# A change to a kernel

A Trainium2 kernel in Tile. Each change is traced through the code before it is run; then its result is given, and at the end why.

## The inputs

From the reference program:

~~~python
D_MODEL = 2048
BATCH = 1
SEQ = 256
DEPTH = 1
D_SSM = D_MODEL // 2
D_ATTN = D_MODEL // 2
D_MIX = D_SSM + D_ATTN
SSM_GROUP = 16
N_SSM_GROUPS = D_SSM // SSM_GROUP
SSM_STATE = 64
DT_MIN = 1e-3
DT_MAX = 1e-1
HEAD_DIM = 128
N_HEADS = D_ATTN // HEAD_DIM
N_KV = 2
HPG = N_HEADS // N_KV
CMP_LEN = 32
CMP_STRIDE = 16
CMP_HIDDEN = 256
SLC_LEN = 64
SLC_TOPK = 16
WINDOW = 512
Q_BLOCK = 128
N_BRANCH = 3
N_BUCKETS = 32
MAX_DISTANCE = 1024
PEER_HEADS = 8
PEER_NKEYS = 128
PEER_EXPERTS = PEER_NKEYS * PEER_NKEYS
PEER_DKEY = 256
PEER_TOPK = 16
PEER_CHUNK = 128
KV_COLS = N_BRANCH * 2 * N_KV * HEAD_DIM
GATE_COLS = N_BRANCH * N_HEADS
D_IN = D_SSM + D_ATTN + KV_COLS + GATE_COLS
N_ADA = 6
EPS = 1e-6
NEG = -1e30
FORCED = 1e6
_first_inputs = first_inputs
_narrow_inputs = first_inputs
CHUNK = 64
D_A = 768
K_A = 31
POOL_WINDOWS = (2, 4, 8, 16)
N_POOL_GROUPS = 4
POOL_GROUP = 128
D_B = N_POOL_GROUPS * POOL_GROUP
D_C = 768
K_C = 3
D_IN_2 = 2 * D_A + D_B + 3 * D_C
def setup_inputs(seed=0):
    out = dict(first_inputs(seed))
    for name, value in second_inputs(seed + 1).items():
        if name != "x":
            out[name + "_2"] = value
    return out
def setup_inputs(seed=0):
    import zlib
    import numpy as np
    out = dict(_drawn_inputs(seed))
    spreads = {}
    factors = {}
    for name, (base, spread) in spreads.items():
        noise = np.random.default_rng([zlib.crc32(name.encode()), seed]).standard_normal(out[name].shape)
        drawn = base * np.exp(spread * noise) if base else spread * noise
        out[name] = __import__('jax').numpy.asarray(drawn.astype(out[name].dtype))
    for name, factor in factors.items():
        out[name] = (out[name] * factor).astype(out[name].dtype)
    return out
~~~

## The kernel

This version passes the check below. Parts that the changes do not touch are left out, as marked.

~~~python
from collections import deque
from contextlib import ExitStack
import concourse.bass as bass
from concourse import mybir
F32 = mybir.dt.float32
F32R = mybir.dt.float32r
BF16 = mybir.dt.bfloat16
I32 = mybir.dt.int32
U32 = mybir.dt.uint32
AF = mybir.ActivationFunctionType
OP = mybir.AluOpType
AX = mybir.AxisListType
PSUM = bass.MemoryType.PSUM
DRAM = bass.MemoryType.DRAM
L = 256
D = 2048
KD = 16
EPS = 1e-6
NEG = -1e30
LOG2E = 1.4426950408889634
LN2_HI = 0.693359375
LN2_LO = -2.12194440e-4
MAGIC = 12582912.0
GE = 8
PE_ADA = [4, 5, 6, 7, 0, 1, 2, 3, 8, 9, 10, 11]
DVE_ADA = list(range(48, 96))
NRAW, NW, NADR, NGT = 4, 3, 2, 18
GATE_COST = 3.6
SLOW = ([1] * 9, [0] * 4, [0] * 6 + [1] * 2, [2] * 4, [1] * 16)
PEER_PUMP, MIX_PUMP = (2.6, 3.6, 3.6), (1.8, 1.8, 2.0, 1.8)
VEC = {}
_at = 0
for _name, _n in (
    ("b_ada", 96), ("norm1", 16), ("norm2", 16), ("beta", 16), ("b_glu", 8), ("final", 16),
    ("g_mix", 16), ("b_gate", 48), ("b_glu2", 12), ("w_dw_a", 186), ("b_dw_a", 6), ("ln_g", 6),
    ("ln_b", 6), ("pool_scale", 4), ("w_dw_c", 18), ("g_mlp", 16), ("g_final", 16),
    ("pe_k", 32), ("pe_v", 32), ("ssm_d", 32),
):
    VEC[_name] = (_at, _n)
    _at += _n
NVEC = _at
CON = {}
_at = 0
for _name, _n in (
    ("ident", 128), ("iota", 128), ("valid", 30), ("decay", 64), ("invcnt", 64), ("rows32", 32),
    ("spread", 128), ("shift", 512), ("flip", 128), ("onehot", 384), ("fan", 256),
):
    CON[_name] = (_at, _n)
    _at += _n
NCON, NCON2 = CON["spread"][0], CON["flip"][0]
def program(tc, I, out):
    nc = tc.nc
    V, S, G, T = nc.vector, nc.scalar, nc.gpsimd, nc.tensor
    with ExitStack() as top:
        body(top, tc, nc, V, S, G, T, I, out)
def body(top, tc, nc, V, S, G, T, I, out):
    def pool(name, space=None, stack=top):
        kw = {} if space is None else {"space": space}
        if space != DRAM:
            kw["reuse_waits"] = "tile"
        return stack.enter_context(tc.tile_pool(name=name, bufs=1, **kw))
    cp = pool("cp")
    wp = pool("wp")
    hp = pool("hp")
    start_stack = ExitStack()
    banks = [start_stack.enter_context(tc.tile_pool(name="ps0", bufs=1, space=PSUM, reuse_waits="tile"))]
    dr = pool("dr", DRAM)
    uid = [0]
    def tl(p, shape, dt=F32, tag=None, bufs=1):
        uid[0] += 1
        return p.tile(shape, dt, name=f"{tag}_{uid[0]}", tag=tag, bufs=bufs)
    def mm_bank():
        return tl(banks[0], [128, 512], F32, "mm", 3)
    def aux_bank():
        return tl(banks[0], [128, 512], F32, "aux", 3 if len(banks) > 1 else 2)
    def acc_bank():
        return tl(banks[0], [128, 512], F32, "acc", 2)
    par = tl(cp, [128, 3, 32], F32, "par")
    nc.sync.dma_start(par, I["ssm_par"])
    con = tl(cp, [128, NCON], F32, "con")
    nc.sync.dma_start(con, I["con"][:, :NCON])
    vec = tl(cp, [128, NVEC], F32, "vec")
    nc.sync.dma_start(vec, I["vec"])
    def C(name):
        a, n = CON[name]
        return con[:, a:a + n]
    def VC(name):
        a, n = VEC[name]
        return vec[:, a:a + n]
    ident = C("ident")
    ones = tl(cp, [128, 128], F32, "ones")
    V.memset(ones, 1.0)
    todo = deque()
    fill = deque()
    purse = [0.0]
    slow = deque()
    def pump(us=2.8, nslow=1):
        if fill:
            fill.popleft()()
        purse[0] = min(purse[0] + us, 6.0)
        while todo and purse[0] > 0:
            cost, fn = todo.popleft()
            with tc.issue_after(last_split[0]):
                fn()
            purse[0] -= cost
        for _ in range(nslow):
            if slow:
                slow.popleft()()
    def flush(queue):
        while queue:
            fn = queue.popleft()
            (fn[1] if queue is todo else fn)()
    last_load, last_split = [None], [None]
    def ins_of(i):
        return getattr(i, "ins", i)
    def load_behind(dst, src):
        if last_load[0] is None:
            nc.sync.dma_start(dst, src)
        else:
            with tc.issue_after(ins_of(last_load[0])):
                nc.sync.dma_start(dst, src)
    def load_half(src):
        r = tl(wp, [128, 1024], F32, "raw", NRAW)
        last_load[0] = nc.sync.dma_start(r, src)
        wh = tl(wp, [128, 1024], F32R, "wh", NW)
        wl = tl(wp, [128, 1024], F32R, "wl", NW)
        S.activation(wh, r, AF.Copy)
        last_split[0] = ins_of(V.tensor_tensor(wl, r, wh.bitcast(F32), op=OP.subtract))
        return wh, wl
    def load_w(src):
        return [load_half(src[:, i * 1024:(i + 1) * 1024]) for i in range(2)]
    adp = [None]
    def big_raw():
        return tl(adp[0][0], [128, 2048], F32, "adr", adp[0][1])
    def block(halves, b):
        wh, wl = halves[b // 8]
        o = (b % 8) * 128
        return wh[:, o:o + 128], wl[:, o:o + 128]
    def mm3(p, w, x, st, sp):
        T.matmul(p, w[0], x[0], start=st, stop=False)
        T.matmul(p, w[0], x[1], start=False, stop=False)
        T.matmul(p, w[1], x[0], start=False, stop=sp)
    class Pair:
        def __init__(self, p, n, tag, bufs):
            self.h = [tl(p, [128, 8, L], F32R, tag, bufs) for _ in range((n + 7) // 8)]
            self.l = [tl(p, [128, 8, L], F32R, tag, bufs) for _ in range((n + 7) // 8)]
        def __getitem__(self, k):
            return self.h[k // 8][:, k % 8], self.l[k // 8][:, k % 8]
    def split(dst, src, eng=None):
        S.activation(dst[0], src, AF.Copy)
        V.tensor_tensor(dst[1], src, dst[0].bitcast(F32), op=OP.subtract)
    def gemm_tile(halves, blocks, x, ks=None):
        p = mm_bank()[:, :L]
        ks = list(range(len(blocks))) if ks is None else ks
        for i, (b, k) in enumerate(zip(blocks, ks)):
            mm3(p, block(halves, b), x[k], i == 0, i == len(blocks) - 1)
        return p
    def row_sum(acc):
        p = aux_bank()[:, :L]
        T.matmul(p, ones, acc, start=True, stop=True)
        return p
    def token_sum(acc):
        p = aux_bank()[:, :2]
        for i in range(2):
            T.matmul(p[:, i:i + 1], acc[:, 128 * i:128 * i + 128], ones[:, 0:1], start=True, stop=True)
        return p
    def small():
        return tl(cp, [128, 2], F32, "nsm", 12)
    def rsqrt_tok(m):
        y, t = small(), small()
        S.activation(y, m, AF.Sqrt)
        V.reciprocal(y, y)
        V.tensor_tensor(t, y, y, op=OP.mult)
        V.tensor_tensor(t, t, m, op=OP.mult)
        V.tensor_scalar(t, t, -0.5, 1.5, op0=OP.mult, op1=OP.add)
        V.tensor_tensor(y, y, t, op=OP.mult)
        return y
    def rstd_tok(p, n):
        m = small()
        V.tensor_scalar(m, p, 1.0 / n, EPS, op0=OP.mult, op1=OP.add)
        return rsqrt_tok(m)
    def spread_tok(y, turned=False):
        dg = tl(cp, [128, 2, 128], F32, "diag", 1)
        V.tensor_tensor(dg, ident.unsqueeze(1).to_broadcast([128, 2, 128]), y.unsqueeze(2).to_broadcast([128, 2, 128]),
                        op=OP.mult)
        p = aux_bank()[:, :L]
        T.matmul(p.rearrange("p (c j) -> p j c", j=4) if turned else p, ones, dg.rearrange("p i t -> p (i t)"),
                 start=True, stop=True)
        r = tl(cp, [128, L], F32, "nrm", 3)
        S.activation(r, p, AF.Copy)
        return r
    def rstd_of(acc, n, turned=False):
        return spread_tok(rstd_tok(token_sum(acc), n), turned)
    class SumSq:
        def __init__(self, scp):
            self.acc = tl(scp, [128, L], F32, "ssq", 2)
            self.scp = scp
            self.n = 0
        def add(self, src, scale=1.0, eng=V):
            if self.n == 0:
                S.activation(self.acc, src, AF.Square, scale=scale)
            else:
                t = tl(self.scp, [128, L], F32, "sqt", 2)
                S.activation(t, src, AF.Square, scale=scale)
                eng.tensor_tensor(self.acc, self.acc, t, op=OP.add)
            self.n += 1
    def scaled_pair(dst, src, gain, rstd, shift, scp):
        t = tl(scp, [128, L], F32, "hft", 2)
        V.scalar_tensor_tensor(t, src, gain, rstd, op0=OP.mult, op1=OP.mult)
        S.activation(dst[0], t, AF.Identity, bias=shift)
        V.scalar_tensor_tensor(dst[1], t, shift, dst[0].bitcast(F32), op0=OP.add, op1=OP.subtract)
    def gained(dst, src, gain):
        S.activation(dst[0], src, AF.Copy, scale=gain)
        V.scalar_tensor_tensor(dst[1], src, gain, dst[0].bitcast(F32), op0=OP.mult, op1=OP.subtract)
    b1 = ExitStack()
# ... lines 216 to 219 left out
    def xtile():
        return tl(cp, [128, 8, L], F32, "b8", 3)
    craw = tl(cp, [128, 16], F32, "craw")
    nc.sync.dma_start(craw, I["c_fm"])
    csig = tl(cp, [128, 16], F32, "csig")
    S.activation(csig, craw, AF.Sigmoid)
# ... lines 226 to 230 left out
    def early_raw():
        n = turn[0] = turn[0] + 1
        if n % 4 == 3:
            return [xtile().rearrange("p a b -> p (a b)")]
        if n % 4 == 0:
            return [tl(kp, [128, 1024], F32, "t4", 2) for _ in range(2)]
        return [big_raw()]
    def ada_parts(b, early=False):
# ... lines 239 to 257 left out
        return [lambda c=c: part(c) for c in range(4)]
    def ada_block(b, early=True):
        for fn in ada_parts(b, early):
            fn()
    def cb_make():
        cb = xtile().rearrange("p a b -> p (a b)")
        nc.sync.dma_start(cb, I["c"].to_broadcast([128, D]))
        sg = big_raw()
        S.activation(sg, cb, AF.Sigmoid)
        V.tensor_tensor(cb, cb, sg, op=OP.mult)
        return cb
    def ada_tile(j):
        raw = big_raw()
        load_behind(raw, I["w_ada_dve"][DVE_ADA.index(j)])
        V.scalar_tensor_tensor(raw, raw, 1.0, cb, op0=OP.mult, op1=OP.mult, accum_out=ada[:, j:j + 1])
    xs = [xtile() for _ in range(2)]
# ... lines 274 to 303 left out
        for i, (wh, wl) in enumerate(halves):
# ... lines 305 to 322 left out
    def smx(n, dt=F32):
        return tl(sp_, [128, n], dt, f"sm{n}", {32: 24, 64: 8, 96: 16}[n])
    def sm():
        return smx(32)
    lr, li, ld = par[:, 0], par[:, 1], par[:, 2]
    def tt(o, a, b, op):
        V.tensor_tensor(o, a, b, op=op)
        return o
    def expo(x, n_=32):
        def sm(dt=F32):
            return smx(n_, dt)
        t = sm()
        V.tensor_scalar(t, x, -87.0, 88.0, op0=OP.max, op1=OP.min)
        n = sm()
        V.tensor_scalar(n, t, LOG2E, MAGIC, op0=OP.mult, op1=OP.add)
# ... lines 338 to 345 left out
        V.tensor_scalar(n, n, 127.0, 8388608.0, op0=OP.add, op1=OP.mult)
        ni = sm(I32)
        V.tensor_copy(ni, n)
        V.scalar_tensor_tensor(q, q, 1.0, ni.bitcast(F32), op0=OP.add, op1=OP.mult)
        return q
    def sincos(x, n_):
        def sm(dt=F32):
            return smx(n_, dt)
        n = sm()
        V.tensor_scalar(n, x, 0.6366197723675814, MAGIC, op0=OP.mult, op1=OP.add)
# ... lines 356 to 363 left out
        V.tensor_single_scalar(q1, q, 1, op=OP.bitwise_and)
        q2 = sm(I32)
        V.tensor_scalar(q2, q, 1, 1, op0=OP.arith_shift_right, op1=OP.bitwise_and)
        qx = sm(I32)
        V.tensor_tensor(qx, q1, q2, op=OP.bitwise_xor)
# ... lines 369 to 374 left out
        V.scalar_tensor_tensor(s, s, 1.0, r, op0=OP.add, op1=OP.mult)
# ... lines 376 to 380 left out
        V.tensor_scalar(c, c, 1.0, None, op0=OP.add)
# ... lines 382 to 395 left out
    def cmul(ore, oim, are, aim, bre, bim, t1, t2, minus=None, eng=V):
        eng.tensor_tensor(t1, are, bre, op=OP.mult)
        eng.tensor_tensor(t2, aim, bim, op=OP.mult)
        eng.tensor_tensor(ore, t1, t2, op=OP.subtract)
        eng.tensor_tensor(t1, are if minus is None else minus, bim, op=OP.mult)
        eng.tensor_tensor(t2, aim, bre, op=OP.mult)
        eng.tensor_tensor(oim, t1, t2, op=OP.add if minus is None else OP.subtract)
    def ssm_params():
# ... lines 404 to 421 left out
        t1, t2 = sm(), sm()
# ... lines 423 to 445 left out
        for lev in range(2):
            P_ = ph[:, lev]
# ... lines 448 to 487 left out
        pw = aux_bank().rearrange("p (r x) -> p r x", r=2)
        T.matmul(pw.rearrange("p r x -> p (r x)"), spread[0:8], w8.rearrange("p r x -> p (r x)"), start=True, stop=True)
        t1, t2 = (tl(pt_, [128, L], F32, "pt", 2) for _ in range(2))
        cmul(bop[:, 0], bop[:, 1], pw[:, 0], pw[:, 1], bw[:, 0], bw[:, 1], t1, t2)
        def a_(r):
            return apow[:, r, :, q0:q0 + 4].rearrange("p k i -> p i k").unsqueeze(3).to_broadcast([128, 4, 5, 16])
        def c_(r):
            return cst[:, r].unsqueeze(2).to_broadcast([128, 4, 5, 16])
# ... lines 496 to 498 left out
        def w_(r):
            return wt[:, 3, r, q0:q0 + 4].unsqueeze(2).to_broadcast([128, 4, 16])
# ... lines 501 to 508 left out
    FULL = list(range(16))
    z8 = xtile()
# ... lines 511 to 513 left out
    def t1k():
        return tl(sp_, [128, L], F32, "t1", 9)
    def by_row(d, q):
        return d[q].rearrange("j h i c -> (h i) j c")
    def ssm_store_u(t, p):
        u = t1k().rearrange("p (j c) -> p j c", j=4)
        S.activation(u, p.rearrange("p (c j) -> p j c", j=4), AF.Copy)
        for q in range(2):
            nc.scalar.dma_start(by_row(udr[t], q), u[64 * q:64 * q + 64])
        nc.gpsimd.dma_start(bias[:, t], udr[t].rearrange("q j h i c -> (q j h) (i c)"))
# ... lines 524 to 552 left out
        def ph_(lev, r):
            p = ph[:, lev, r, q0:q0 + 4]
            return (p.unsqueeze(2) if lev == 0 else p.unsqueeze(3)).to_broadcast([128, 4, 8, 8])
        def v8(x):
            return x.rearrange("p (i a b) -> p i a b", i=4, a=8)
# ... lines 558 to 573 left out
        st = sts[t % len(sts)]
        def c63(x):
            return x.rearrange("p (i c) -> p i c", i=4)[:, :, 0:63]
# ... lines 577 to 587 left out
        up, kop, cop, st = mid.pop(t)
        py = aux_bank()[:, :L].rearrange("p (i c) -> p i c", i=4)
# ... lines 590 to 650 left out
    def compress(s):
        got = {}
        def part(c):
# ... lines 654 to 687 left out
            else:
                q = aux_bank()[:, :256].rearrange("p (g d) -> p g d", g=2)
                for g in range(2):
                    for m in range(2):
                        T.matmul(q[:, g], hid[:, m, 128 * g:128 * g + 128], w2[:, 1, m], start=(m == 0), stop=(m == 1))
                S.activation(vc, q, AF.Copy)
        return [lambda c=c: part(c) for c in range(4)]
    fill.extend(compress(0) + compress(1))
    gate = tl(ap_, [128, 2, 32], F32, "gate")
    p = aux_bank()[:, :64].rearrange("p (i g) -> p i g", i=2)
    for i in range(2):
        T.transpose(p[:, i], gsig[:, i * 128:(i + 1) * 128], ident[:32, :32])
    V.tensor_copy(gate, p)
    def relative():
        rb = tl(ap_, [33, 8], F32, "rb")
        V.memset(rb, NEG)
        nc.sync.dma_start(rb[0:32], I["rel_bias"])
        p = aux_bank()[:8, :384]
        T.matmul(p, rb, con2[:33, 128:512], start=True, stop=True)
        rv = tl(ap_, [8, 384], F32, "rv")
        V.tensor_copy(rv, p)
        rdr = tl(dr, [8, 384], F32, "rdr")
        nc.sync.dma_start(rdr, rv)
        for hh in range(8):
            hk = tl(ap_, [128, L], F32, "t1", 8)
            nc.sync.dma_start(hk, bass.AP(tensor=rdr.tensor, offset=rdr.offset + hh * 384, ap=[[1, 128], [1, L]]))
            p = aux_bank()[:, :L]
            T.matmul(p, con2[:, 0:128], hk, start=True, stop=True)
            S.activation(bias[:, hh], p, AF.Copy)
    vsw = tl(ap_, [128, 2, 512], F32, "vsw")
    for f in range(4):
        vt = tl(ap_, [128, L], F32, "t1", 8)
        S.activation(vt, gemm_tile(load_w(win[17 + f]), FULL, h1), AF.Copy)
        p = aux_bank()[:, :L].rearrange("p (i d) -> p i d", i=2)
        for i in range(2):
            T.transpose(p[:, i], vt[:, 128 * i:128 * i + 128], ident)
# ... lines 724 to 730 left out
    def q_tile(f):
        qy[f] = tl(ap_, [128, L], F32, "qy", 11)
        S.activation(qy[f], gemm_tile(load_w(win[9 + f]), FULL, h1), AF.Copy, scale=128.0 ** -0.5)
        pump(0, SLOW[2][f])
    def compressed(g):
        p2 = aux_bank()[:, :256].rearrange("p (i t) -> p i t", i=2)
        for i in range(2):
            nk = 7 if i == 0 else 15
            p = aux_bank()[:, :64].rearrange("p (h n) -> p h n", h=4)
            for hd in range(4):
                T.matmul(p[:, hd, :15], qy[4 * g + hd][:, i * 128:(i + 1) * 128], kc[:, g, 0:15], start=True, stop=True)
            lc = tl(ap_, [128, 4, 16], F32, "lc", 2)
            lv = lc[:, :, :nk]
            V.tensor_tensor(lv, p[:, :, :nk], bias[:, 4 * g:4 * g + 4, 31 + 128 * (1 - i):256:16], op=OP.add)
            mx = tl(ap_, [128, 4], F32, "mx8", 4)
            V.tensor_reduce(mx, lv, axis=AX.X, op=OP.max)
            V.tensor_tensor(lv, lv, mx.unsqueeze(2).to_broadcast([128, 4, nk]), op=OP.subtract)
            S.activation(lv, lv, AF.Exp)
            sm4 = tl(ap_, [128, 4], F32, "mx8", 4)
# ... lines 750 to 753 left out
            G.memset(pc, 0.0)
            V.tensor_tensor(lv, lv, C("valid")[:, 15 * i:15 * i + nk].unsqueeze(1).to_broadcast([128, 4, nk]), op=OP.mult)
            V.tensor_tensor(pc[:, :, :nk], lv, sm4.unsqueeze(2).to_broadcast([128, 4, nk]), op=OP.mult)
            T.transpose(p2[:, i], pc.rearrange("p h n -> p (h n)"), ident)
        S.activation(ptc[:, g].rearrange("p (i t) -> p i t", i=2), p2, AF.Copy)
# ... lines 759 to 761 left out
    def attend_a(hd):
        soft[hd] = []
        for i in range(2):
            n = 128 * (i + 1)
            p = aux_bank()[:, :2 * n].rearrange("p (b s) -> p b s", b=2)
            T.matmul(p, qy[hd][:, i * 128:(i + 1) * 128], ksw[:, hd // 4, :, :n], start=True, stop=True)
            lg = tl(ap_, [128, 2, n], F32, f"lg{i}", 3)
            bsl = bias[:, hd, 128 * (1 - i):256]
            V.tensor_tensor(lg, p, bsl.unsqueeze(1).to_broadcast([128, 2, n]), op=OP.add)
            mx = tl(ap_, [128, 2], F32, "mx2", 8)
            V.tensor_reduce(mx, lg, axis=AX.X, op=OP.max, negate=True)
            sm2 = tl(ap_, [128, 2], F32, "mx2", 8)
            for b in range(2):
# ... lines 775 to 777 left out
            for b in range(2):
                S.activation(lg[:, b], lg[:, b], AF.Copy, scale=sm2[:, b:b + 1])
            soft[hd].append(lg)
    def attend_b(hd):
        g = hd // 4
        pts = []
        for i, lg in enumerate(soft.pop(hd)):
            pt = aux_bank()[:, :256 * (i + 1)].rearrange("p (b s t) -> p b s t", b=2, t=128)
            for b in range(2):
                for s in range(i + 1):
                    T.transpose(pt[:, b, s], lg[:, b, s * 128:(s + 1) * 128], ident)
            pts_ = tl(ap_, [128, 2, i + 1, 128], F32, f"pts{i}", 2)
            S.activation(pts_, pt, AF.Copy)
            pts.append(pts_)
        po = acc_bank()[:, :L]
        r = 32 * (hd % 4)
        T.matmul(po, vc[r:r + 32, g], ptc[r:r + 32, g], start=True, stop=False)
        for i in range(2):
            for b in range(2):
                for s in range(i + 1):
                    T.matmul(po[:, i * 128:(i + 1) * 128], vsw[:, s, b * 256 + g * 128:b * 256 + g * 128 + 128],
                             pts[i][:, b, s], start=False, stop=(i == 1 and b == 1 and s == 1))
        ss_a.add(po)
        mixed[8 + hd] = tl(ap_, [128, L], F32R, "qy", 11), ql[hd // 4][:, hd % 4]
        gained(mixed[8 + hd], po, VC("beta")[:, 8 + hd:9 + hd])
    q_tile(0)
    q_tile(1)
# ... lines 805 to 814 left out
    compressed(1)
    zp = Pair(hp, 8, "hp", 4)
    for t in range(8):
        split(zp[t], z8[:, t])
    ss_s = SumSq(norm)
    zm = Pair(hp, 8, "hp", 4)
    for c in range(4):
        hv = load_w(I["w_glu"][c])
        for f in range(2):
# ... lines 824 to 827 left out
            o = tl(ap_, [128, L], F32, "t1", 8)
            V.tensor_tensor(o, z8[:, t], sg, op=OP.mult)
            ss_s.add(o)
            mixed[t] = zm[t]
            gained([v.rearrange("p (c j) -> p j c", j=4) for v in zm[t]], o.rearrange("p (j c) -> p j c", j=4),
                   VC("beta")[:, t:t + 1])
        if c == 0:
# ... lines 835 to 843 left out
    V.tensor_tensor(g1, ada[:, 32:48], VC("b_ada")[:, 32:48], op=OP.add)
    xs = [xtile() for _ in range(2)]
    for i in range(2):
        nc.sync.dma_start(xs[i], I["x"][:, i * 8:(i + 1) * 8, :])
    ss2 = SumSq(norm)
    def out_tile(d):
        hv = load_w(I["w_out"][d])
        p = mm_bank().rearrange("p (s t) -> p s t", s=2)
        for s in (1, 0):
            for k in range(8 * s, 8 * s + 8):
                mm3(p[:, s], block(hv, k), mixed[k], k == 8 * s, k == 8 * s + 7)
        return p
    ahead = deque([out_tile(0)])
    rs = [None, rstd_of(ss_a.acc, 1024)]
    for d in range(16):
        if d < 15:
            ahead.append(out_tile(d + 1))
        if d == 0:
            rs[0] = rstd_of(ss_s.acc, 1024, True)
        p = ahead.popleft()
        xt = xs[d // 8][:, d % 8]
        t1, t2 = tl(ap_, [128, L], F32, "t1", 8), tl(ap_, [128, L], F32, "t1", 8)
        V.tensor_tensor(t1, p[:, 1], rs[1], op=OP.mult)
        V.tensor_tensor(t2, p[:, 0], rs[0], op=OP.mult)
        G.tensor_tensor(t1, t1, t2, op=OP.add)
        V.scalar_tensor_tensor(xt, t1, g1[:, d:d + 1], xt, op0=OP.mult, op1=OP.add)
        ss2.add(xt, eng=G if d < 15 else V)
        pump(0, SLOW[4][d])
    flush(slow)
    gain2 = tl(cp, [128, 16], F32, "gain2")
    V.tensor_tensor(gain2, ada[:, 64:80], VC("b_ada")[:, 64:80], op=OP.add)
    V.scalar_tensor_tensor(gain2, gain2, 1.0, VC("norm2"), op0=OP.add, op1=OP.mult)
    sh2 = tl(cp, [128, 16], F32, "sh2")
    V.tensor_tensor(sh2, ada[:, 48:64], VC("b_ada")[:, 48:64], op=OP.add)
    rstd2 = rstd_of(ss2.acc, D)
    b1.close()
    pp = ExitStack()
    pe = pool("pe", stack=pp)
    xdr = tl(dr, [128, 16, L], F32, "xdr")
    for i in range(2):
        nc.sync.dma_start(xdr[:, 8 * i:8 * i + 8], xs[i])
    h2 = Pair(hp, 16, "hp", 4)
    for k in range(KD):
        scaled_pair(h2[k], xs[k // 8][:, k % 8], gain2[:, k:k + 1], rstd2, sh2[:, k:k + 1], norm)
    acts = {}
    eslot = tl(pe, [128, 3, L], F32, "eslot")
    se_stack = ExitStack()
    se_ = pool("sel", stack=se_stack)
    keys = tl(se_, [128, 2, 128], F32, "keys")
    nc.sync.dma_start(keys, I["peer_keys"])
    iota = C("iota")
    iota16 = tl(se_, [128, 16], BF16, "iota16")
    V.tensor_copy(iota16, iota[:, 0:16])
    v12 = [tl(se_, [128, 8, 2, 16], F32, "v12", 2) for _ in range(2)]
    i12 = [tl(se_, [128, 8, 2, 16], U32, "i12", 2) for _ in range(2)]
    sv = [tl(se_, [128, 8, 16], F32, "sv", 2) for _ in range(2)]
    si = [tl(se_, [128, 8, 16], U32, "si", 2) for _ in range(2)]
    def top16(vals, idx, src, n):
        V.max(vals[:, 0:8], src)
        V.max_index(idx[:, 0:8], vals[:, 0:8], src)
        rest = tl(se_, [128, 128], F32, "rest", 2)[:, :n]
        V.match_replace(rest, vals[:, 0:8], src, -3.0e38)
        V.max(vals[:, 8:16], rest)
        V.max_index(idx[:, 8:16], vals[:, 8:16], rest)
    def select(hd, q1, q2):
        for i in range(2):
            p = aux_bank()[:, :256]
            T.matmul(p[:, 0:128], q1[:, i * 128:(i + 1) * 128], keys[:, 0], start=True, stop=True)
            T.matmul(p[:, 128:256], q2[:, i * 128:(i + 1) * 128], keys[:, 1], start=True, stop=True)
            sc = tl(se_, [128, 2, 128], F32, "sc", 2)
            S.activation(sc.rearrange("p a b -> p (a b)"), p, AF.Copy)
            for a in range(2):
                yield
                top16(v12[i][:, hd, a], i12[i][:, hd, a], sc[:, a], 128)
            yield
            cand = tl(se_, [128, 88], F32, "cand", 2)
            for r0, nr, w, at in ((0, 1, 16, 0), (1, 3, 8, 16), (4, 12, 4, 40)):
                V.tensor_tensor(cand[:, at:at + nr * w].rearrange("p (r c) -> p r c", r=nr),
                                v12[i][:, hd, 0, r0:r0 + nr].unsqueeze(2).to_broadcast([128, nr, w]),
                                v12[i][:, hd, 1, 0:w].unsqueeze(1).to_broadcast([128, nr, w]), op=OP.add)
            top16(sv[i][:, hd], si[i][:, hd], cand, 88)
            yield
    esel = [tl(se_, [128, 3, 128], F32, "esel", 2) for _ in range(2)]
    def slots(i, h0, nh):
        n = 16 * nh
        heads = slice(h0, h0 + nh)
        es = esel[i][:, :, 16 * h0:16 * h0 + n]
        pos = si[i][:, heads].rearrange("p h s -> p (h s)")
        sh = tl(se_, [128, 3, n], U32, "sh", 1)
        V.tensor_single_scalar(sh[:, 0], pos, 3, op=OP.logical_shift_right)
        V.tensor_single_scalar(sh[:, 1], pos, 2, op=OP.logical_shift_right)
# ... lines 935 to 939 left out
        V.scalar_tensor_tensor(r, f[:, 0], -1.0, r, op0=OP.add, op1=OP.max)
        V.tensor_scalar(u, r, 4.0, 24.0, op0=OP.mult, op1=OP.add)
        V.tensor_scalar(w, r, 8.0, 8.0, op0=OP.mult, op1=OP.add)
        V.tensor_tensor(u, u, w, op=OP.min)
        V.scalar_tensor_tensor(u, r, 16.0, u, op0=OP.mult, op1=OP.min)
        yield
        rc = tl(se_, [128, 2, n], BF16, "rc", 1)
        V.tensor_copy(rc[:, 0], r)
        V.tensor_tensor(rc[:, 1], f[:, 2], u, op=OP.subtract)
        num = tl(se_, [128, nh, 2, 16], BF16, "num", 1)
        V.tensor_copy(num, i12[i][:, heads])
        for a in range(2):
            yield
            hot = tl(se_, [128, n, 16], BF16, "hot", 1)
            V.tensor_tensor(hot, rc[:, a].unsqueeze(2).to_broadcast([128, n, 16]),
                            iota16.unsqueeze(1).to_broadcast([128, n, 16]), op=OP.is_equal)
            h4 = hot.rearrange("p (h s) r -> p h s r", h=nh)
            V.tensor_tensor(h4, h4, num[:, :, a].unsqueeze(2).to_broadcast([128, nh, 16, 16]), op=OP.mult)
            yield
            for m in (8, 4, 2):
                V.tensor_tensor(hot[:, :, 0:m], hot[:, :, 0:m], hot[:, :, m:2 * m], op=OP.add)
            V.tensor_tensor(es[:, a], hot[:, :, 0], hot[:, :, 1], op=OP.add)
        yield
        e = sv[i][:, heads]
        top = tl(se_, [128, nh], F32, "first", 1)
        V.tensor_copy(top, e[:, :, 0])
        V.tensor_tensor(e, e, top.unsqueeze(2).to_broadcast([128, nh, 16]), op=OP.subtract)
        S.activation(e, e, AF.Exp)
        se = tl(se_, [128, nh], F32, "se", 1)
        V.tensor_reduce(se, e, axis=AX.X, op=OP.add)
        V.reciprocal(se, se)
        V.tensor_tensor(es[:, 2].rearrange("p (h s) -> p h s", h=nh), e, se.unsqueeze(2).to_broadcast([128, nh, 16]), op=OP.mult)
        yield
        if h0 + nh < 8:
            return
        p = aux_bank()[:, :384].rearrange("p (a t) -> p a t", a=3)
        for a in range(3):
            T.transpose(p[:, a], esel[i][:, a], ident)
        S.activation(eslot[:, :, i * 128:(i + 1) * 128], p, AF.Copy)
    def in_pieces(run, n, cost):
        for _ in range(n):
            todo.append((cost, lambda: next(run, None)))
    NG = 128 // GE
    gdr = tl(dr, [16, 128, 128, 16], F32, "gdr")
    gst = {}
    AHEAD = 6
    def up_tile(g, e):
        if e == 0:
            acts[g] = tl(pe, [128, GE, L], F32, "act", AHEAD)
        p = gemm_tile(load_w(I["peer_u"][g * GE + e]), FULL, h2)
        S.activation(acts[g][:, e], p, AF.Gelu_apprx_tanh)
    def gate_tokens(b):
        if b % 2 == 0:
            gst[0] = tl(ga, [128, 128, 16], F32, "gst", 2)
        st = gst[0]
        io = iota.unsqueeze(1).to_broadcast([128, 4, 128])
        for q in range(2):
            t = 8 * b + 4 * q
            def fan(col):
                return col[:, t:t + 4].unsqueeze(2).to_broadcast([128, 4, 128])
            oh2 = tl(ga, [128, 4, 128], F32R, "oh2", 2)
            oh1 = tl(ga, [128, 4, 128], F32, "oh1", 2)
            row = tl(ga, [128, 4, 2, 128], F32R, "row", 2)
            V.tensor_tensor(oh1, io, fan(eslot[:, 0]), op=OP.is_equal)
            V.tensor_tensor(oh2, io, fan(eslot[:, 1]), op=OP.is_equal)
            for j in range(4):
                S.activation(row[:, j, 0], oh1[:, j], AF.Copy, scale=gh[:, t + j:t + j + 1].bitcast(F32))
            G.tensor_tensor(row[:, :, 1], oh1, fan(gl), op=OP.mult)
            for i in range(2):
                p = aux_bank().rearrange("p (t a e) -> p t a e", t=2, a=2)
                for j in range(2):
                    T.matmul(p[:, j].rearrange("p a e -> p (a e)"), oh2[:, 2 * i + j],
                             row[:, 2 * i + j].rearrange("p a e -> p (a e)"), start=True, stop=True)
                at = (t + 2 * i) % 16
                o = st[:, :, at:at + 2].rearrange("p e t -> p t e")
                S.activation(o, p[:, :, 0], AF.Copy)
                V.tensor_tensor(o, p[:, :, 1], o, op=OP.add)
        if b % 2:
            nc.sync.dma_start(gdr[b // 2], st)
    def weigh(g):
        gt = tl(pw, [128, 16, GE, 16], F32, "p8", 4)
        nc.sync.dma_start(gt, gdr[:, :, g * GE:(g + 1) * GE, :].rearrange("b p e t -> p b e t"))
        a = acts.pop(g)
        w = Pair(pw, GE, "p8", 4)
        for q in range(4):
            sl = slice(q * GE // 4, (q + 1) * GE // 4)
            V.tensor_tensor(a[:, sl].rearrange("p e (b t) -> p e b t", t=16), a[:, sl].rearrange("p e (b t) -> p e b t", t=16),
                            gt[:, :, sl].rearrange("p b e t -> p e b t"), op=OP.mult)
            S.activation(w.h[0][:, sl], a[:, sl], AF.Copy)
            V.tensor_tensor(w.l[0][:, sl], a[:, sl], w.h[0][:, sl].bitcast(F32), op=OP.subtract)
        return w
    def down(src, w, d_done):
        for dp in range(8):
            hv = load_w(src[dp])
            for f in range(2):
                p = gemm_tile(hv, list(range(8 * f, 8 * f + 8)), w)
                d_done(2 * dp + f, p)
    ups = deque((g, e) for g in range(NG) for e in range(GE))
    for hd in range(8):
        qs = []
        for a in range(2):
            q = tl(se_, [128, L], F32, "pq", 4)
            S.activation(q, gemm_tile(load_w(I["peer_w_q"][2 * hd + a]), FULL, h2), AF.Copy)
            qs.append(q)
            pump(PEER_PUMP[0])
        in_pieces(select(hd, *qs), 8, 0.9)
        if hd >= 2:
            up_tile(*ups.popleft())
            pump(PEER_PUMP[0])
        if hd % 4 == 3:
            for i in range(2):
                in_pieces(slots(i, hd - 3, 4), 8, 0.9)
    while todo:
        up_tile(*ups.popleft())
        pump(PEER_PUMP[1])
    se_stack.close()
    ga_stack = ExitStack()
    ga = pool("gates", stack=ga_stack)
    gh, gl = tl(ga, [128, L], F32R, "gh"), tl(ga, [128, L], F32, "gl")
    S.activation(gh, eslot[:, 2], AF.Copy)
    V.tensor_tensor(gl, eslot[:, 2], gh.bitcast(F32), op=OP.subtract)
    for b in range(32):
        todo.append((GATE_COST, lambda b=b: gate_tokens(b)))
    while todo:
        up_tile(*ups.popleft())
        pump(PEER_PUMP[2])
    ga_stack.close()
    pw = pool("pw", stack=pp)
    while len(ups) > (NG - AHEAD) * GE:
        up_tile(*ups.popleft())
    ss3, ss4 = SumSq(norm), SumSq(norm)
    gmix = tl(cp, [128, 16], F32, "gmix")
    V.tensor_tensor(gmix, VC("final"), VC("g_mix"), op=OP.mult)
    last = {}
    def moe_done(d, p):
        xt = xs[d // 8][:, d % 8]
        if g == 0:
            S.activation(xt, p, AF.Copy)
            return
        if g < NG - 1:
            V.tensor_tensor(xt, p, xt, op=OP.add)
            if g == NG - 2:
                V.scalar_tensor_tensor(xt, xt, g2[:, d:d + 1], last["x"][d // 8][:, d % 8], op0=OP.mult, op1=OP.add)
            return
        V.scalar_tensor_tensor(xt, p, g2[:, d:d + 1], xt, op0=OP.mult, op1=OP.add)
        eng = G if d < 14 else V
        ss3.add(xt, eng=eng)
        ss4.add(xt, scale=VC("final")[:, d:d + 1], eng=eng)
        gained(last["h"][d], xt, gmix[:, d:d + 1])
    adp[0] = pw, 1
    g2 = tl(cp, [128, 16], F32, "g2")
    for g in range(NG):
        w = weigh(g)
        if 1 <= g <= 8:
            for j in range(2):
                ada_tile(78 + 2 * g + j)
        if g == NG - 2:
            V.tensor_tensor(g2, ada[:, 80:96], VC("b_ada")[:, 80:96], op=OP.add)
            last["x"] = [tl(pe, [128, 8, L], F32, "act", AHEAD) for _ in range(2)]
            for i in range(2):
                nc.sync.dma_start(last["x"][i], xdr[:, 8 * i:8 * i + 8])
        if g == NG - 1:
            h = last["h"] = Pair(hp, 16, "hp", 4)
        down(I["peer_v"][g], w, moe_done)
        for e in range(GE):
            if ups:
                up_tile(*ups.popleft())
    p3 = token_sum(ss3.acc)
    m4 = small()
    V.tensor_scalar(m4, p3, EPS / D, EPS * EPS, op0=OP.mult, op1=OP.add)
    V.scalar_tensor_tensor(m4, token_sum(ss4.acc), 1.0 / D, m4, op0=OP.mult, op1=OP.add)
    rab = spread_tok(rsqrt_tok(m4))
    ra = spread_tok(rstd_tok(p3, D))
    pp.close()
    p2_ = ExitStack()
    b2 = pool("b2", stack=p2_)
    abc = Pair(b2, 16, "B8", 4)
    early_stack = ExitStack()
    b2e = pool("b2e", stack=early_stack)
    def u1():
        return tl(b2e, [128, L], F32, "u1", 8)
    def later(cost, fn, *a, **kw):
        todo.append((cost, lambda: fn(*a, **kw)))
    r2 = tl(b2e, [128, L], F32, "r2")
    V.tensor_tensor(r2, rab, rab, op=OP.mult)
    def rescale(k):
        xt = xs[k // 8][:, k % 8]
        V.scalar_tensor_tensor(xt, xt, VC("final")[:, k:k + 1], ra, op0=OP.mult, op1=OP.mult)
    w_in2 = I["w_in2"]
    ua = tl(b2e, [128, 6, 30 + L], F32, "ua")
    V.memset(ua[:, :, 0:30], 0.0)
    va = tl(b2e, [128, 6, L], F32, "va")
    mu = tl(b2e, [128, L], F32, "mu")
    wa = VC("w_dw_a").rearrange("p (i k) -> p i k", i=6)
    def conv_a(i):
        def first():
            V.tensor_scalar(va[:, i], ua[:, i, 0:L], wa[:, i, 0:1], VC("b_dw_a")[:, i:i + 1], op0=OP.mult, op1=OP.add)
        def tap(k):
            V.scalar_tensor_tensor(va[:, i], ua[:, i, k:k + L], wa[:, i, k:k + 1], va[:, i], op0=OP.mult, op1=OP.add)
        def total():
            if i == 0:
                V.tensor_copy(mu, va[:, 0])
            else:
                V.tensor_tensor(mu, mu, va[:, i], op=OP.add)
        later(0.4, first)
        for k in range(1, 31):
            later(0.35, tap, k)
        later(0.35, total)
    for i in range(6):
        pa = gemm_tile(load_w(w_in2[2 * i]), FULL, h)
        ta = u1()
        V.tensor_tensor(ta, pa, rab, op=OP.mult)
        pump(MIX_PUMP[0])
        pg = gemm_tile(load_w(w_in2[2 * i + 1]), FULL, h)
        sg = u1()
        V.tensor_tensor(sg, pg, rab, op=OP.mult)
        S.activation(sg, sg, AF.Sigmoid, bias=VC("b_glu2")[:, 6 + i:7 + i])
        V.scalar_tensor_tensor(ua[:, i, 30:], ta, VC("b_glu2")[:, i:i + 1], sg, op0=OP.add, op1=OP.mult)
        pump(MIX_PUMP[0])
        conv_a(i)
    for k in range(KD):
# ... lines 1161 to 1163 left out
    for i in range(6):
        gc = u1()
        S.activation(gc, gemm_tile(load_w(w_in2[12 + 2 * i]), FULL, h), AF.Copy)
        pump(MIX_PUMP[1])
        px = gemm_tile(load_w(w_in2[13 + 2 * i]), FULL, h)
        cin = tl(b2e, [128, 2 + L], F32, "cin", 2)
        V.memset(cin[:, 0:2], 0.0)
        V.tensor_tensor(gc, px, gc, op=OP.mult)
# ... lines 1172 to 1176 left out
        V.tensor_tensor(co, co, rab, op=OP.mult)
        convs.append(co)
        pump(MIX_PUMP[1] - 0.8)
    for i in range(6):
        t = u1()
        V.tensor_tensor(t, gemm_tile(load_w(w_in2[24 + i]), FULL, h), convs[i], op=OP.mult)
        split(abc[10 + i], t)
        pump(MIX_PUMP[0])
    wg = tl(b2e, [128, 4, 128], F32, "wg")
    nc.sync.dma_start(wg, I["w_pool"])
    def pooled(g, zb):
        w = 2 << g
# ... lines 1189 to 1198 left out
        V.tensor_tensor(po[:, 0:16], po[:, 0:16], zb[:, 0:16], op=OP.subtract)
        p = aux_bank()[:, :L]
        T.matmul(p, wg[:, g], po, start=True, stop=True)
        t = u1()
        S.activation(t, p, AF.Copy, scale=VC("pool_scale")[:, g:g + 1])
        split(abc[6 + g], t)
    for g in range(4):
        zb = u1()
        V.tensor_tensor(zb, gemm_tile(load_w(w_in2[30 + g]), FULL, h), rab, op=OP.mult)
        pump(MIX_PUMP[3])
        todo.appendleft((2.5, lambda g=g, zb=zb: pooled(g, zb)))
    ln = {}
    def ln_mean():
        ln["mean"] = tl(b2e, [128, L], F32, "mu2")
        S.activation(ln["mean"], row_sum(mu), AF.Copy, scale=1.0 / 768)
        ln["ss"] = SumSq(norm)
    def ln_center(i):
        V.tensor_tensor(va[:, i], va[:, i], ln["mean"], op=OP.subtract)
        ln["ss"].add(va[:, i])
    def ln_rstd():
        ln["r"] = rstd_of(ln["ss"].acc, 768)
    def ln_silu(i):
        t = u1()
        V.scalar_tensor_tensor(t, va[:, i], VC("ln_g")[:, i:i + 1], ln["r"], op0=OP.mult, op1=OP.mult)
        sg = u1()
        S.activation(sg, t, AF.Sigmoid, bias=VC("ln_b")[:, i:i + 1])
        V.scalar_tensor_tensor(t, t, VC("ln_b")[:, i:i + 1], sg, op0=OP.add, op1=OP.mult)
        split(abc[i], t)
# ... lines 1227 to 1234 left out
    def gate_row(d):
        gates[d] = []
        for b in range(3):
            gt = tl(b2, [128, L], F32, "gt", NGT)
            V.tensor_tensor(gt, gemm_tile(load_w(I["w_gate"][3 * d + b]), FULL, h), rab, op=OP.mult)
            S.activation(gt, gt, AF.Sigmoid, bias=VC("b_gate")[:, 16 * b + d:16 * b + d + 1])
            gates[d].append(gt)
            if todo:
                pump(MIX_PUMP[2])
    def merge(d):
        if not branch:
            early_stack.close()
            branch["merged"] = Pair(pool("b2l", stack=p2_), 16, "mg", 4)
        hv = load_w(I["w_abc"][d])
        gts = gates.pop(d)
        for b, (lo, hi) in enumerate(((0, 6), (6, 10), (10, 16))):
            bl = list(range(lo, hi))
            p = gemm_tile(hv, bl, abc, ks=bl)
            V.tensor_tensor(gts[b], p, gts[b], op=OP.mult)
        V.tensor_tensor(gts[0], gts[0], gts[1], op=OP.add)
        V.tensor_tensor(gts[0], gts[0], gts[2], op=OP.add)
        split(branch["merged"][d], gts[0])
    at = 0
    for d in range(16):
        gate_row(d)
        if len(gates) * 3 + 3 > NGT:
            flush(todo)
        for _ in range(2):
            if not todo and at <= d:
                merge(at)
                at += 1
    while at < 16:
        merge(at)
        at += 1
    merged = branch["merged"]
    ss5 = SumSq(norm)
    hm = Pair(hp, 16, "hp", 4)
    for d in range(16):
        p = gemm_tile(load_w(I["w_o"][d]), FULL, merged)
        xt = xs[d // 8][:, d % 8]
        V.tensor_tensor(xt, p, xt, op=OP.add)
        ss5.add(xt)
        gained(hm[d], xt, VC("g_mlp")[:, d:d + 1])
    r5 = rstd_of(ss5.acc, D)
    p2_.close()
# ... lines 1280 to 1283 left out
    def mlp_up(g):
        hid[g] = Pair(ml, 8, "hid", 6)
        for e in range(8):
            p = gemm_tile(load_w(I["w_up"][8 * g + e]), FULL, hm)
            t = tl(ml, [128, L], F32, "m1", 4)
            V.tensor_tensor(t, p, r5, op=OP.mult)
            V.scalar_tensor_tensor(t, t, 0.0, t, op0=OP.max, op1=OP.mult)
            split(hid[g][e], t)
    mlp_up(0)
    for g in range(8):
        if g + 1 < 8:
            mlp_up(g + 1)
        def mlp_done(d, p, last=(g == 7)):
            xt = xs[d // 8][:, d % 8]
            V.tensor_tensor(xt, p, xt, op=OP.add)
            if last:
                ss6.add(xt)
                S.activation(xt, xt, AF.Copy, scale=VC("g_final")[:, d:d + 1])
        down(I["w_down"][g], hid.pop(g), mlp_done)
    r6 = rstd_of(ss6.acc, D)
    for d in range(16):
        xt = xs[d // 8][:, d % 8]
# ... lines 1306 to 1309 left out
def _fm(w, blocks=None):
    import numpy as np
    k, f = w.shape
    return np.ascontiguousarray(w.reshape(k // 128, 128, f // 128, 128).transpose(2, 1, 0, 3)).reshape(f // 128, 128, k)
def _cols(v):
    return v.reshape(-1, 128).T
def _spread(w, axis):
    import numpy as np
    w = np.moveaxis(w, axis, 0)
    v = w.reshape((-1, 4, 2, 16) + w.shape[1:])
    v = np.moveaxis(v, 1, 3).reshape(w.shape)
    return np.moveaxis(v, 0, axis)
def layout(a):
# ... lines 1323 to 1345 left out
    r["w_out"] = _fm(np.concatenate([_spread(w[:1024], 0), w[1024:]]))
    def st(v):
        return v.reshape(32, 2, 64).transpose(1, 2, 0).reshape(128, 32)
    ldt = np.broadcast_to(a["ssm_log_dt"][0][:, None], (64, 64))
# ... lines 1350 to 1421 left out
def kernel(**inputs):
# ... lines 1423 to 1428 left out
    I = {k[3:]: nc.dram_tensor(k, v.shape, mybir.dt.from_np(v.dtype), kind="ExternalInput").ap() for k, v in arrays.items()}
    out = nc.dram_tensor("out_0", (16, 128, L), F32, kind="ExternalOutput").ap()
# ... lines 1431 to 1436 left out
~~~

## The check

Each version is built for the chip and then run in the instruction-level simulator with its race detector on. The run must end, and the outputs must be finite and agree with the reference within bounds. A version can fail by a data race, a semaphore race, a deadlock, NaN or inf, wrong values, a read of memory that it has not written, or a refusal by the build. The simulator fills memory that was never written with NaN and refuses most reads of bytes that still belong to an earlier tile. Tile gives a tile its slot at its first write; tiles of one tag take their slots in the order in which the code first writes them, while other ready work may be reordered; a deadlock over slots is found when the kernel is built. The race detector takes semaphore waits and drains, with what follows from them, as order. Queue order serves between TensorE's matmuls and transposes, except in the row-tile case below; on another engine it does not order a compute instruction's write after an earlier compute instruction's read, whatever the distance. It also counts as data races, when nothing orders them, two engines on one PSUM bank and 32-partition quadrant, reads included; two matmuls from different row tiles of one tiling mode into one bank and quadrant; and two Pool instructions in which different Q7 cores both read or both write the same 16 partitions, the cores being counted from each operand's start partition. A wait on an engine's compute instruction covers its earlier compute instructions. Most reads of SBUF or PSUM bytes last written under another tensor's name are refused, padding included.

## Change 1, to the kernel above

~~~diff
--- before.py
+++ after.py
@@ -22,12 +22,13 @@
 LN2_LO = -2.12194440e-4
 MAGIC = 12582912.0
 GE = 8
+AHEAD = 8
 PE_ADA = [4, 5, 6, 7, 0, 1, 2, 3, 8, 9, 10, 11]
 DVE_ADA = list(range(48, 96))
 NRAW, NW, NADR, NGT = 4, 3, 2, 18
-GATE_COST = 3.6
+GATE_COST, LEAD = 1.8, 2
 SLOW = ([1] * 9, [0] * 4, [0] * 6 + [1] * 2, [2] * 4, [1] * 16)
-PEER_PUMP, MIX_PUMP = (2.6, 3.6, 3.6), (1.8, 1.8, 2.0, 1.8)
+PEER_PUMP, MIX_PUMP = (2.6, 3.4, 2.8), (1.8, 1.8, 2.0, 1.8)
 VEC = {}
 _at = 0
 for _name, _n in (
@@ -886,6 +887,8 @@
     for k in range(KD):
         scaled_pair(h2[k], xs[k // 8][:, k % 8], gain2[:, k:k + 1], rstd2, sh2[:, k:k + 1], norm)
     acts = {}
+    free = [tl(pe, [128, GE, L], F32, f"act{i}") for i in range(AHEAD - 3)]
+    free[2:2] = [z8, *xs]
     eslot = tl(pe, [128, 3, L], F32, "eslot")
     se_stack = ExitStack()
     se_ = pool("sel", stack=se_stack)
@@ -982,51 +985,60 @@
     NG = 128 // GE
     gdr = tl(dr, [16, 128, 128, 16], F32, "gdr")
     gst = {}
-    AHEAD = 6
     def up_tile(g, e):
         if e == 0:
-            acts[g] = tl(pe, [128, GE, L], F32, "act", AHEAD)
+            acts[g] = free.pop(0)
         p = gemm_tile(load_w(I["peer_u"][g * GE + e]), FULL, h2)
         S.activation(acts[g][:, e], p, AF.Gelu_apprx_tanh)
-    def gate_tokens(b):
-        if b % 2 == 0:
+    rows = deque()
+    def gate_rows(q):
+        t = 4 * q
+        io = iota.unsqueeze(1).to_broadcast([128, 4, 128])
+        def fan(col):
+            return col[:, t:t + 4].unsqueeze(2).to_broadcast([128, 4, 128])
+        oh2 = tl(ga, [128, 4, 128], F32R, "oh2", LEAD + 1)
+        oh1 = tl(ga, [128, 4, 128], F32, "oh1", 2)
+        row = tl(ga, [128, 4, 2, 128], F32R, "row", LEAD + 1)
+        V.tensor_tensor(oh1, io, fan(eslot[:, 0]), op=OP.is_equal)
+        V.tensor_tensor(oh2, io, fan(eslot[:, 1]), op=OP.is_equal)
+        for j in range(4):
+            S.activation(row[:, j, 0], oh1[:, j], AF.Copy, scale=gh[:, t + j:t + j + 1].bitcast(F32))
+        G.tensor_tensor(row[:, :, 1], oh1, fan(gl), op=OP.mult)
+        rows.append((oh2, row))
+    def gate_tokens(q):
+        if q % 4 == 0:
             gst[0] = tl(ga, [128, 128, 16], F32, "gst", 2)
-        st = gst[0]
-        io = iota.unsqueeze(1).to_broadcast([128, 4, 128])
-        for q in range(2):
-            t = 8 * b + 4 * q
-            def fan(col):
-                return col[:, t:t + 4].unsqueeze(2).to_broadcast([128, 4, 128])
-            oh2 = tl(ga, [128, 4, 128], F32R, "oh2", 2)
-            oh1 = tl(ga, [128, 4, 128], F32, "oh1", 2)
-            row = tl(ga, [128, 4, 2, 128], F32R, "row", 2)
-            V.tensor_tensor(oh1, io, fan(eslot[:, 0]), op=OP.is_equal)
-            V.tensor_tensor(oh2, io, fan(eslot[:, 1]), op=OP.is_equal)
-            for j in range(4):
-                S.activation(row[:, j, 0], oh1[:, j], AF.Copy, scale=gh[:, t + j:t + j + 1].bitcast(F32))
-            G.tensor_tensor(row[:, :, 1], oh1, fan(gl), op=OP.mult)
-            for i in range(2):
-                p = aux_bank().rearrange("p (t a e) -> p t a e", t=2, a=2)
-                for j in range(2):
-                    T.matmul(p[:, j].rearrange("p a e -> p (a e)"), oh2[:, 2 * i + j],
-                             row[:, 2 * i + j].rearrange("p a e -> p (a e)"), start=True, stop=True)
-                at = (t + 2 * i) % 16
-                o = st[:, :, at:at + 2].rearrange("p e t -> p t e")
-                S.activation(o, p[:, :, 0], AF.Copy)
-                V.tensor_tensor(o, p[:, :, 1], o, op=OP.add)
-        if b % 2:
-            nc.sync.dma_start(gdr[b // 2], st)
-    def weigh(g):
-        gt = tl(pw, [128, 16, GE, 16], F32, "p8", 4)
+        oh2, row = rows.popleft()
+        for i in range(2):
+            p = aux_bank().rearrange("p (t a e) -> p t a e", t=2, a=2)
+            for j in range(2):
+                T.matmul(p[:, j].rearrange("p a e -> p (a e)"), oh2[:, 2 * i + j],
+                         row[:, 2 * i + j].rearrange("p a e -> p (a e)"), start=True, stop=True)
+            at = 4 * (q % 4) + 2 * i
+            o = gst[0][:, :, at:at + 2].rearrange("p e t -> p t e")
+            S.activation(o, p[:, :, 0], AF.Copy)
+            V.tensor_tensor(o, p[:, :, 1], o, op=OP.add)
+        if q % 4 == 3:
+            nc.sync.dma_start(gdr[q // 4], gst[0])
+    def gate_step(q):
+        if q >= LEAD:
+            gate_tokens(q - LEAD)
+        if q < 64:
+            gate_rows(q)
+    def gates_of(g):
+        gt = tl(pw, [128, 16, GE, 16], F32, "p8", 5)
         nc.sync.dma_start(gt, gdr[:, :, g * GE:(g + 1) * GE, :].rearrange("b p e t -> p b e t"))
+        return gt
+    def weigh(g, gt):
         a = acts.pop(g)
-        w = Pair(pw, GE, "p8", 4)
+        w = Pair(pw, GE, "p8", 5)
         for q in range(4):
             sl = slice(q * GE // 4, (q + 1) * GE // 4)
             V.tensor_tensor(a[:, sl].rearrange("p e (b t) -> p e b t", t=16), a[:, sl].rearrange("p e (b t) -> p e b t", t=16),
                             gt[:, :, sl].rearrange("p b e t -> p e b t"), op=OP.mult)
             S.activation(w.h[0][:, sl], a[:, sl], AF.Copy)
             V.tensor_tensor(w.l[0][:, sl], a[:, sl], w.h[0][:, sl].bitcast(F32), op=OP.subtract)
+        free.append(a)
         return w
     def down(src, w, d_done):
         for dp in range(8):
@@ -1058,51 +1070,58 @@
     gh, gl = tl(ga, [128, L], F32R, "gh"), tl(ga, [128, L], F32, "gl")
     S.activation(gh, eslot[:, 2], AF.Copy)
     V.tensor_tensor(gl, eslot[:, 2], gh.bitcast(F32), op=OP.subtract)
-    for b in range(32):
-        todo.append((GATE_COST, lambda b=b: gate_tokens(b)))
+    for q in range(64 + LEAD):
+        todo.append((GATE_COST, lambda q=q: gate_step(q)))
+    n0 = len(ups)
     while todo:
         up_tile(*ups.popleft())
         pump(PEER_PUMP[2])
+    print("ups", 128 - n0, n0 - len(ups))
     ga_stack.close()
     pw = pool("pw", stack=pp)
-    while len(ups) > (NG - AHEAD) * GE:
-        up_tile(*ups.popleft())
     ss3, ss4 = SumSq(norm), SumSq(norm)
     gmix = tl(cp, [128, 16], F32, "gmix")
     V.tensor_tensor(gmix, VC("final"), VC("g_mix"), op=OP.mult)
-    last = {}
     def moe_done(d, p):
-        xt = xs[d // 8][:, d % 8]
+        xt, sm = xs[d // 8][:, d % 8], total[d // 8][:, d % 8]
         if g == 0:
-            S.activation(xt, p, AF.Copy)
+            S.activation(sm, p, AF.Copy)
             return
         if g < NG - 1:
-            V.tensor_tensor(xt, p, xt, op=OP.add)
+            V.tensor_tensor(sm, p, sm, op=OP.add)
             if g == NG - 2:
-                V.scalar_tensor_tensor(xt, xt, g2[:, d:d + 1], last["x"][d // 8][:, d % 8], op0=OP.mult, op1=OP.add)
+                V.scalar_tensor_tensor(xt, sm, g2[:, d:d + 1], xt, op0=OP.mult, op1=OP.add)
             return
         V.scalar_tensor_tensor(xt, p, g2[:, d:d + 1], xt, op0=OP.mult, op1=OP.add)
         eng = G if d < 14 else V
         ss3.add(xt, eng=eng)
         ss4.add(xt, scale=VC("final")[:, d:d + 1], eng=eng)
-        gained(last["h"][d], xt, gmix[:, d:d + 1])
+        gained(last[d], xt, gmix[:, d:d + 1])
     adp[0] = pw, 1
     g2 = tl(cp, [128, 16], F32, "g2")
+    gt = gates_of(0)
+    for _ in range(2):
+        up_tile(*ups.popleft())
+    w = weigh(0, gt)
+    wn = weigh(1, gates_of(1))
+    while len(ups) > (NG - AHEAD) * GE:
+        up_tile(*ups.popleft())
+    total = [free.pop(0) for _ in range(2)]
     for g in range(NG):
-        w = weigh(g)
+        if g:
+            w = wn if g == 1 else weigh(g, gates_of(g))
         if 1 <= g <= 8:
             for j in range(2):
                 ada_tile(78 + 2 * g + j)
         if g == NG - 2:
             V.tensor_tensor(g2, ada[:, 80:96], VC("b_ada")[:, 80:96], op=OP.add)
-            last["x"] = [tl(pe, [128, 8, L], F32, "act", AHEAD) for _ in range(2)]
             for i in range(2):
-                nc.sync.dma_start(last["x"][i], xdr[:, 8 * i:8 * i + 8])
+                nc.sync.dma_start(xs[i], xdr[:, 8 * i:8 * i + 8])
         if g == NG - 1:
-            h = last["h"] = Pair(hp, 16, "hp", 4)
+            h = last = Pair(hp, 16, "hp", 4)
         down(I["peer_v"][g], w, moe_done)
         for e in range(GE):
-            if ups:
+            if g > 1 and ups:
                 up_tile(*ups.popleft())
     p3 = token_sum(ss3.acc)
     m4 = small()
~~~

### Trace

1. The hunks in order.
 - Constants: `AHEAD = 8`, `GATE_COST, LEAD = 1.8, 2`, `PEER_PUMP` (2.6, 3.4, 2.8).
 - After `acts = {}`: five tiles `act0..act4` in `pe`, and `free[2:2] = [z8, *xs]`. This touches tag `b8` of `cp`, which has 3 slots.
 - `up_tile`: takes its tile from `free.pop(0)` instead of tag `act`.
 - `gate_rows`/`gate_tokens`/`gate_step`: row building leads the matmuls by 2; `oh2` and `row` get 3 slots, `oh1` stays 2, `gst` stays 2; PSUM tag `aux`.
 - `gates_of`/`weigh`: tag `p8` goes from 4 to 5 slots; `free.append(a)` at the end.
 - Driver: 66 queue entries, a `print`, and the old fill loop moved behind `weigh(1, gates_of(1))`.
 - `moe_done`: the sum moves from `xs` to `total`; `xs` is reloaded from `xdr` at g = 14; `last` becomes the Pair itself.
 - Main loop: `weigh(0)` and `weigh(1)` come before it; ups are issued only for g > 1.

2. Gate lead. Step q runs `gate_tokens(q - 2)` and then `gate_rows(q)`. q = 0, 1: rows only, deque length 2. q = 2: tokens(0) pops row 0, then row 2 is made. Slots of `row`: at most 2 are held while the third is written. q = 65: tokens(63), no rows. Write columns are `4*(q%4)+2*i`: q = 0 gives 0, 2; q = 3 gives 12, 14; all 16 columns are covered before the DMA to `gdr[q // 4]`, q = 63 giving `gdr[15]`. Token t = 4q agrees with 16·(q//4) + 4·(q%4). Every matmul pair uses `start=True` and nothing accumulates later, so the bits cleared by the second matmul do no harm. G touches only `row`, `oh1` and `gl`, all in SBUF. Values here are unchanged.

3. Does `free` run empty in the gate phase? In the head loop there are 22 pumps of 2.6, about 57 us of budget against 96 pieces × 0.9 = 86.4. The remaining 29 or so at 3.4 takes about 9 ups; with the 6 from the head loop, about 15. The gate phase takes 66 × 1.8 / 2.8, about 43. The total is about 58, below 64, and two more ups follow. Indices stay at g ≤ 7, so 8 entries suffice, and `acts[1]` (16 ups) is complete before `weigh(1)`. No pop from an empty list there.

4. Tag `p8` with 5 slots: `gates_of(0)` 1, Pair(0) 2, `gates_of(1)` reuses or adds 1, Pair(1) 2. The gate tile of 0 is last read in `weigh(0)`, so its slot frees; both Pairs hold 4 slots and a gate tile holds the fifth. For g = 2 the gate tile takes the slot left by gt(1), and Pair(2) takes the two slots left by Pair(0), whose readers are `down` at g = 0, earlier in the code. No cycle arises.

5. `total = [free.pop(0) for _ in range(2)]`. At this point 64 ups are done, `acts[0..7]` took all eight initial entries, and `weigh(0)`, `weigh(1)` appended act0 and act1. So `total` is act0 and act1, and `free` is empty. g = 0 writes all of `sm` before g = 1 reads it.

6. Rotation from there. Initial order: act0, act1, z8, xs0, xs1, act2, act3, act4. Loop g = 2: `weigh(2)` appends z8, and the ups give `acts[8]` = z8. g = 3: `acts[9]` = xs0. g = 4: `acts[10]` = xs1. g = 7: `acts[13]` = act4. g = 8: `weigh(8)` frees z8, so `acts[14]` = z8. g = 9: `weigh(9)` frees xs0, so `acts[15]` = xs0. Question: is `acts[15]` consumed before `nc.sync.dma_start(xs[i], xdr[...])`? That DMA is at g == NG - 2 = 14, while `weigh(15, ...)` reads `acts[15]` at g = 15. The DMA, and then `moe_done` writing `xt` at g = 14, overwrite xs0 first. Group 15 would be weighed with residual values in place of activations: finite, wrong. This fault holds for this version if it runs.

7. Tag `b8`. `xtile()` is `tl(cp, [128, 8, L], F32, "b8", 3)`: three slots. The old last accesses of z8 are in the glu loop, `V.tensor_tensor(o, z8[:, t], sg, ...)`, before `xs = [xtile() for _ in range(2)]` is filled by `nc.sync.dma_start(xs[i], I["x"]...)`. Now z8 is also accessed as `acts[2]`, `acts[8]` and `acts[14]`, after xs. All three of z8, xs0, xs1 must therefore hold slots together. Three slots would hold them if no other `b8` tile is live.

8. Is another `b8` tile live? `cb_make` has `cb = xtile().rearrange(...)` and returns it; `ada_tile` reads `cb` in `V.scalar_tensor_tensor(raw, raw, 1.0, cb, ...)`. `ada_tile(78 + 2 * g + j)` runs at g = 1..8, long after xs is loaded. Between the xs load and that loop no printed line makes `cb` again (the gap in `slots` and those before are no such place), so `cb` was made before xs. The assignment itself is in a left-out line; with the printed helper it is a `b8` tile. In the old code cb, xs0 and xs1 fill exactly three slots, z8 having been released.

9. Now the new lifetimes: cb until loop g = 8, z8 until `weigh(14)`, and xs0 and xs1 both past that: four tiles on three slots. A slot is free only when every accessor of its tile is done. The first write of xs1 then waits for the release of cb or z8. z8's remaining accessors include the Gelu writes into `acts[2]`, whose matmuls read `h2`; `h2` is built from `scaled_pair(h2[k], xs[k // 8][:, k % 8], ...)` and `rstd2`, which need xs1. cb's last accessors sit in the main loop, where `load_behind` issues their loads behind weight loads whose slots wait for up matmuls that read `h2`, which needs xs1. The wait closes on itself, with no alternative order.

10. Remaining places. `moe_done` at g = 14 reads `xt` freshly reloaded, with Tile ordering the DMA. `pe` shrinks from 6 × 8 KiB to 5 × 8 KiB, `p8` grows by 8 KiB in `pw`, and `row` and `oh2` grow by 4 KiB and 2 KiB in `ga`; the total cannot be formed from the printed lines. The `print` has no effect on the build.

11. Weighing. Two faults stand. The slot cycle on `b8` (step 9) is met when the kernel is built and does not depend on timing; its one unseen link is the assignment of `cb`. The overwrite of `acts[15]` in xs0 (step 6) would give wrong values if the build got through. The forecast is a deadlock over slots, with wrong values as the fallback.

Verdict before the run: it deadlocks (chance of passing: 2 in 100).

### Result

The version deadlocked.

~~~text
DeadlockException: Deadlock detected!
Tile b8_951_5036 (needed by I-5038, InstDMACopy from kernel.py::848) is waiting for a slot of tag 'b8' of pool 'cp' (bufs=3); all of that tag's slots are held by b8_313_1536, b8_342_1670, b8_950_5035.
Tile t1_1138_6230 (needed by I-6232, InstTensorTensor from kernel.py::868) is waiting for a slot of tag 't1' of pool 'att' (bufs=8); all of that tag's slots are held by t1_1068_5782, t1_1079_5855, t1_1090_5928, t1_1101_6001, t1_1112_6074, t1_1123_6147, t1_1134_6220, t1_1137_6229.
Tile wh_1202_6435 (needed by I-6437, InstActivation from kernel.py::128) is waiting for a slot of tag 'wh' of pool 'wp' (bufs=3); all of that tag's slots are held by wh_1191_6366, wh_1194_6372, wh_1199_6429.
Tile raw_1227_6603 (needed by I-6604, InstDMACopy from kernel.py::125) is waiting for a slot of tag 'raw' of pool 'wp' (bufs=4); all of that tag's slots are held by raw_1201_6433, raw_1206_6490, raw_1209_6496, raw_1224_6597.
If the tiles on a line above must be live at the same time, raise bufs= for their tag or give some of them another tag.
  line 1450, in kernel: with tile.TileContext(nc) as tc:
~~~

## Trying a fix

Step 9 found it: b8_951, first written by the DMA at line 848, is likely xs[1]; b8_950, b8_313 and b8_342, likely xs[0], z8 and cb, hold all three slots. Drop z8, lower AHEAD and its up budget; this also moves acts[15] off xs, step 6.

~~~diff
--- before.py
+++ after.py
@@ -23,5 +23,5 @@
 MAGIC = 12582912.0
 GE = 8
-AHEAD = 8
+AHEAD = 7
 PE_ADA = [4, 5, 6, 7, 0, 1, 2, 3, 8, 9, 10, 11]
 DVE_ADA = list(range(48, 96))
@@ -29,5 +29,5 @@
 GATE_COST, LEAD = 1.8, 2
 SLOW = ([1] * 9, [0] * 4, [0] * 6 + [1] * 2, [2] * 4, [1] * 16)
-PEER_PUMP, MIX_PUMP = (2.6, 3.4, 2.8), (1.8, 1.8, 2.0, 1.8)
+PEER_PUMP, MIX_PUMP = (2.6, 3.4, 3.4), (1.8, 1.8, 2.0, 1.8)
 VEC = {}
 _at = 0
@@ -888,6 +888,6 @@
         scaled_pair(h2[k], xs[k // 8][:, k % 8], gain2[:, k:k + 1], rstd2, sh2[:, k:k + 1], norm)
     acts = {}
-    free = [tl(pe, [128, GE, L], F32, f"act{i}") for i in range(AHEAD - 3)]
-    free[2:2] = [z8, *xs]
+    free = [tl(pe, [128, GE, L], F32, f"act{i}") for i in range(AHEAD - 2)]
+    free[2:2] = xs
     eslot = tl(pe, [128, 3, L], F32, "eslot")
     se_stack = ExitStack()
~~~

z8 ends before xs[1] needs its slot. Seven tiles admit 56 ups: 15 before the gates, about 35 during them at 3.4, two after. The five-tile rotation puts acts[12] and acts[13] in xs, both weighed before the reload at g = 14, and acts[15] in act3. Five act tiles and five p8 slots cost what six and four did. Left-out lines and an unseen fault remain the risk. Chance of passing: 85 in 100.

The patched version passed the check.

The pass confirms the build, the space and the values of the three edits together. It proves neither step 6's overwrite nor the 3.4 pump alone, and the patched version was not run on a chip. The patch cures the fault. It gives up the eighth activation buffer and z8's reuse, and about seven of the roughly 42 ups issued beside the gates. Naming cb as a holder rests on a left-out line, as "likely" says.

## Why change 1 failed

The rule that decides the case is Tile's: a slot returns only after every accessor of its tile, so a tile's last use in the code sets how long the slot is held. A later tile of the tag whose first write is a precondition of that last use can then never get the slot.

Before the change, `z8` ended in the glu loop, `V.tensor_tensor(o, z8[:, t], sg, op=OP.mult)`, and that work needs nothing from the two `xs` tiles that are made after it.

On a chip. The build stops while the instructions are being ordered, so no program exists and nothing reaches a chip.

The trace in hindsight. The forecast was right, and step 9 decided it. Step 8 rested on the left-out assignment of `cb`, and step 11 said so.

Step 6's second fault recounts correctly, but no run reached it: the failing version stopped at the build. The patched version lacks it, since xs0 and xs1 serve as `acts[2]`, `acts[3]`, `acts[7]`, `acts[8]`, `acts[12]` and `acts[13]`, all weighed before the reload. The space totals that step 10 left open are settled by the patched version: it keeps five act tiles in `pe` and the same tags and slots in `ga` and `pw` as the failing version, and it was built.

To carry over. When a change reuses an old tile as a later buffer, recount its tag's slots over the longer lifetime, and ask whether the next tile of that tag must be written before the old one's new last use. If the tile has a second role later, also walk the buffer rotation to the iteration where it is reloaded.
